# A change to a kernel

A Trainium2 kernel in raw Bass. Each change is traced through the code before it is run; then its result is given, and at the end why.

## The inputs

From the reference program:

~~~python
D_MODEL = 2048
BATCH = 1
SEQ = 512
DEPTH = 2
N_MIXERS = 2
N_ATTN_LAYERS = (DEPTH + 1) // 2
N_LRU_LAYERS = DEPTH // 2
HEAD_DIM = 64
N_HEADS = D_MODEL // HEAD_DIM
N_KV_HEADS = N_HEADS // 8
GROUP = N_HEADS // N_KV_HEADS
WINDOW = 128
BLOCK = 128
Q_W = N_HEADS * HEAD_DIM
KV_W = N_KV_HEADS * HEAD_DIM
ATTN_IN_W = Q_W + 2 * KV_W + Q_W
LRU_W = D_MODEL
LRU_BLOCK_W = 256
N_LRU_BLOCKS = LRU_W // LRU_BLOCK_W
CONV_W = 4
C_RG = 8.0
LRU_IN_W = 2 * LRU_W
NORM_EPS = 1e-6
MASK_VALUE = -1e30
kernel_name = "hybrid_swa_sink_rglru_interleaved"
_drawn_inputs = setup_inputs
def setup_inputs(seed: int = 0) -> dict:
    key = jax.random.key(seed)
    ks = jax.random.split(key, 16)
    f32 = jnp.float32
    nrm = lambda k, shape, fan_in: jax.random.normal(k, shape, f32) * (fan_in ** -0.5)
    x = jax.random.normal(ks[0], (BATCH, SEQ, D_MODEL), f32)
    norm_pre = 1.0 + 0.05 * jax.random.normal(ks[1], (DEPTH, D_MODEL), f32)
    norm_post = 1.0 + 0.05 * jax.random.normal(ks[2], (DEPTH, D_MODEL), f32)
    attn_w_in = nrm(ks[3], (N_ATTN_LAYERS, D_MODEL, ATTN_IN_W), D_MODEL)
    attn_w_out = nrm(ks[4], (N_ATTN_LAYERS, Q_W, D_MODEL), Q_W)
    attn_sinks = 0.5 * jax.random.normal(ks[5], (N_ATTN_LAYERS, N_HEADS), f32)
    lru_w_in = nrm(ks[6], (N_LRU_LAYERS, D_MODEL, LRU_IN_W), D_MODEL)
    lru_conv_w = nrm(ks[7], (N_LRU_LAYERS, CONV_W, LRU_W), CONV_W)
    lru_conv_b = 0.01 * jax.random.normal(ks[8], (N_LRU_LAYERS, LRU_W), f32)
    lru_w_a = nrm(ks[9], (N_LRU_LAYERS, N_LRU_BLOCKS, LRU_BLOCK_W, LRU_BLOCK_W), LRU_BLOCK_W)
    lru_b_a = 0.01 * jax.random.normal(ks[10], (N_LRU_LAYERS, N_LRU_BLOCKS, LRU_BLOCK_W), f32)
    lru_w_x = nrm(ks[11], (N_LRU_LAYERS, N_LRU_BLOCKS, LRU_BLOCK_W, LRU_BLOCK_W), LRU_BLOCK_W)
    lru_b_x = 0.01 * jax.random.normal(ks[12], (N_LRU_LAYERS, N_LRU_BLOCKS, LRU_BLOCK_W), f32)
    u = jax.random.uniform(ks[13], (N_LRU_LAYERS, LRU_W), f32, 0.9, 0.999)
    a0 = u ** (1.0 / C_RG)
    lru_lambda = jnp.log(a0) - jnp.log1p(-a0)
    lru_w_out = nrm(ks[14], (N_LRU_LAYERS, LRU_W, D_MODEL), LRU_W)
    return {
        "x": x, "norm_pre": norm_pre, "norm_post": norm_post,
        "attn_w_in": attn_w_in, "attn_w_out": attn_w_out, "attn_sinks": attn_sinks,
        "lru_w_in": lru_w_in, "lru_conv_w": lru_conv_w, "lru_conv_b": lru_conv_b,
        "lru_w_a": lru_w_a, "lru_b_a": lru_b_a, "lru_w_x": lru_w_x, "lru_b_x": lru_b_x,
        "lru_lambda": lru_lambda, "lru_w_out": lru_w_out,
    }
def setup_inputs(seed=0):
    import zlib
    import numpy as np
    out = dict(_drawn_inputs(seed))
    spreads = {}
    factors = {'attn_sinks': 3.428, 'lru_b_a': 50.218, 'lru_b_x': 24.845}
    for name, (base, spread) in spreads.items():
        noise = np.random.default_rng([zlib.crc32(name.encode()), seed]).standard_normal(out[name].shape)
        drawn = base * np.exp(spread * noise) if base else spread * noise
        out[name] = __import__('jax').numpy.asarray(drawn.astype(out[name].dtype))
    for name, factor in factors.items():
        out[name] = (out[name] * factor).astype(out[name].dtype)
    return out
~~~

## The kernel

This version passes the check below. Parts that the changes do not touch are left out, as marked.

~~~python
from contextlib import ExitStack
import concourse.bass as bass
from concourse import mybir
F32 = mybir.dt.float32
F32R = mybir.dt.float32r
ALU = mybir.AluOpType
ACT = mybir.ActivationFunctionType
AX_X = mybir.AxisListType.X
ds = bass.ds
P = 128
SEQ = 512
D = 2048
KT = D // P
ST = SEQ // P
HEAD = 64
# ... lines 16 to 18 left out
CHUNKS = D // 256
# ... lines 20 to 24 left out
DEPTH = 4
LRU_DEPTH = 3
U_V, U_K, U_Q = 0, 4, 8
U_ATT = 12
U_O1 = U_ATT + 8 * CHUNKS - 4
U_LRU = U_O1 + 40
U_O2 = U_LRU + 9 * CHUNKS
UNITS = U_O2 + 40
# ... lines 33 to 38 stand in the diff
def t_index(c, b, k):
    return 7 * c + (0 if b == 0 else 2 * b - 1 + k)
# ... lines 41 to 49 stand in the diff
        if slot(v) == slot(u):
            n += 16
            if U_LRU <= v < U_O2 and (v - U_LRU) % 9 == 8:
                n += 16
    return n
def build(nc, x, norm_pre, norm_post, w_in, w_out, sinks, l_in, conv_w, conv_b, w_a, b_a, w_x, b_x,
          lam, l_out, out):
    ctx = ExitStack()
    with ctx:
        base = (nc.sbuf_base + 63) // 64 * 64
        cursor = [base]
        def place(name, shape, dt, at=None):
# ... lines 62 to 64 left out
            if at is None:
                at = cursor[0]
                cursor[0] += (size + 31) // 32 * 32
            return nc.alloc_sbuf_tensor_at(name, shape, dt, offset=at)
        def sem(name):
            return ctx.enter_context(nc.semaphore(name))
        u_hi = place("u_hi", [P, KT, SEQ], F32R)
        u_lo = place("u_lo", [P, KT, SEQ], F32R)
# ... lines 73 to 84 left out
        eps = place("eps", [P, 1], F32)
        stat = place("stat", [P, 128], F32)
# ... lines 87 to 96 left out
        K = 1024
        gain_pre = place("gain_pre", [P, D], F32, y_at)
        un = place("un", [P, 2, D], F32, y_at + 8 * K)
# ... lines 100 to 127 left out
        bank = [ctx.enter_context(nc.psum_tensor(f"bank{i}", [P, 512], F32)) for i in range(8)]
        x_landed = [sem(f"x_landed{i}") for i in range(ST)]
        small_landed = sem("small_landed")
        row_landed = sem("row_landed")
        gain_spread = sem("gain_spread")
        gain_kept = sem("gain_kept")
# ... lines 134 to 136 left out
        raw_landed = [sem(f"raw_landed{i}") for i in range(DEPTH)]
        hi_done = sem("hi_done")
        lo_done = sem("lo_done")
        weights_used = sem("weights_used")
        consts_ready = sem("consts_ready")
# ... lines 142 to 145 left out
        sq_done = sem("sq_done")
        root_done = sem("root_done")
        sum_done = sem("sum_done")
        rstd_done = sem("rstd_done")
        scaled_done = sem("scaled_done")
        hg_done = sem("hg_done")
        h_ready = sem("h_ready")
        un_ready = sem("un_ready")
        u_turned = sem("u_turned")
        u_hi_done = sem("u_hi_done")
        u_lo_done = sem("u_lo_done")
# ... lines 157 to 164 left out
        gate_ready = sem("gate_ready")
# ... lines 166 to 190 left out
        xb_proj = sem("xb_proj")
# ... lines 192 to 211 left out
        LAM, B_A, B_X, CONV_B, CONV_W = 0, 16, 32, 48, 64
# ... lines 213 to 218 left out
        def _(sp):
            def load(s, u, free_after, src, parts=1):
                if free_after is not None:
                    sp.wait_ge(lo_done, free_after)
                dst = raw[:, s, :].rearrange("p (k n) -> p k n", n=src[0].shape[2])
                at = 0
                for part in src:
                    k = part.shape[1]
                    sp.dma_start(dst[:, at:at + k, :], part).then_inc(raw_landed[s], 16)
# ... lines 228 to 245 left out
            for v, r0, n in rows:
                sp.dma_start(vec_rows[r0:r0 + n * KT, :], v).then_inc(small_landed, 16)
# ... lines 248 to 288 left out
            for st in range(ST):
                for half in range(2):
                    sp.wait_ge(h_ready, 4 * (ST + st) + 2 * half + 2)
                    cols = slice(half * D // 2, (half + 1) * D // 2)
                    sp.dma_start(out[st * P:(st + 1) * P, cols], h[:, st, cols]).then_inc(stored, 16)
            sp.wait_ge(stored, 32 * ST)
        @block.gpsimd
        def _(pool):
            nc.gpsimd.memset(ones_row[:], 1.0).then_inc(consts_ready, 1)
            nc.gpsimd.memset(ident[:], 0.0).then_inc(consts_ready, 1)
            nc.gpsimd.memset(mask[:], 0.0).then_inc(consts_ready, 1)
            nc.gpsimd.memset(eps[:], EPS).then_inc(consts_ready, 1)
            pool.wait_ge(consts_ready, 4)
            nc.gpsimd.affine_select(out=ident[:], in_=ident[:], compare_op=ALU.not_equal, fill=1.0, base=0,
                                    pattern=[[-1, P]], channel_multiplier=1).then_inc(consts_ready, 1)
            nc.gpsimd.affine_select(out=mask[:], in_=mask[:], compare_op=ALU.is_ge, fill=MASKED, base=-1,
                                    pattern=[[1, 2 * P]], channel_multiplier=-1).then_inc(consts_ready, 1)
            pool.wait_ge(consts_ready, 6)
            nc.gpsimd.affine_select(out=mask[:], in_=mask[:], compare_op=ALU.is_ge, fill=MASKED, base=P,
                                    pattern=[[-1, 2 * P]], channel_multiplier=1).then_inc(consts_ready, 1)
            nc.gpsimd.memset(stat[:, 127:128], 0.0).then_inc(mix_ready, 1)
            nc.gpsimd.memset(stat[:, 125:126], 0.0).then_inc(ix_done, 1)
            def gate_mix(c):
                pool.wait_ge(pv_read, 4 * c + 4)
                pool.wait_ge(gate_ready, c + 2)
# ... lines 314 to 323 left out
            pool.dma_start(gain_pre[:], norm_pre[1:2, :].to_broadcast([P, D])).then_inc(pre2_landed, 16)
            pool.wait_ge(pre2_landed, 16)
            for st in range(ST):
                if st >= 2:
                    pool.wait_ge(u_turned, 4 * (ST + st - 1))
                for j in range(4):
                    cols = slice(512 * j, 512 * j + 512)
                    pool.wait_ge(h_ready, 4 * st + j + 1)
                    nc.gpsimd.tensor_tensor(un[:, st % 2, cols], h[:, st, cols], gain_pre[:, cols], ALU.mult)\
                        .then_inc(hg_done, 1)
                if st < 2:
                    pool.dma_start(x_again[st][:], x[(st + 2) * P:(st + 3) * P, :]).then_inc(again_landed[st], 16)
            def lru_product(j):
                pool.wait_ge(i_done, j + 1)
                nc.gpsimd.tensor_tensor(ig[:], ig[:], xc[:], ALU.mult).then_inc(ix_done, 1)
# ... lines 339 to 344 left out
        def _(act):
            def split_hi(s, u, landed_at, used):
                act.wait_ge(raw_landed[s], landed_at)
                if used is not None:
                    act.wait_ge(weights_used, used)
# ... lines 350 to 381 stand in the diff
            for t in range(2):
                for half in range(2):
                    nc.scalar.activation(kc[64 * half:64 * half + 64, 2 * t + 1, :],
                                         bank[4 + t][64:128, :], ACT.Copy).then_inc(k_kept, 1)
            def kg_build(c, group):
                act.wait_ge(k_kept, 8)
                nc.scalar.activation(kg_hi[:], kc[:, group, :], ACT.Copy).then_inc(kg_hi_done, 1)
            def v_build(c, group):
                act.wait_ge(v_kept, 4)
                nc.scalar.activation(v_both[:, :, 0:HEAD], vc[:, :, ds(group * HEAD, HEAD)], ACT.Copy)\
                    .then_inc(v_hi_done, 1)
            def q_kept(c):
                for t in range(2):
                    if t == 0:
                        act.wait_ge(q_proj, c + 1)
                    else:
                        act.wait_ge(weights_used, U_Q + 4 + 8 * c)
                    for odd in range(2):
                        rows = slice(HEAD * odd, HEAD * odd + HEAD)
                        nc.scalar.activation(q_both[rows, 2 * t + odd, :], bank[t][rows, :], ACT.Copy,
                                             scale=HEAD ** -0.5).then_inc(q_hi_done, 1)
# ... lines 403 to 420 left out
            def att_slot(c, s):
                for step in ATT_STEPS.get(s, ()):
                    if step[0] == "T":
# ... lines 424 to 427 left out
                        nc.scalar.activation(pt_hi[:, k, :], bank[6][:], ACT.Copy).then_inc(pt_hi_done, 1)
                    elif step[0] == "V":
                        act.wait_ge(pv_done, 4 * c + step[1] + 1)
                        nc.scalar.activation(pv_low[:], bank[7][HEAD:P, :], ACT.Copy).then_inc(pv_low_kept, 1)
# ... lines 432 to 434 left out
            def mix_split(layer, w):
                act.wait_ge(lmix_ready if layer else mix_ready, w + (1 if layer else 2))
                act.wait_ge(weights_used, (U_O2 - 1 if layer else U_O1) - 3 + w // 2)
                nc.scalar.activation(u_hi[:, 2 * w:2 * w + 2, :], mix[:, 2 * w:2 * w + 2, :], ACT.Copy)\
                    .then_inc(mix_hi, 1)
            def att_body(c, last):
                for s in range(8 if last else 16):
# ... lines 442 to 451 left out
                    if s == 8 or (last and s == 7):
                        act.wait_ge(mix_ready, c + 1)
                        for t in range(2):
                            if t == 0:
                                act.wait_ge(gate_proj, c + 1)
                            else:
                                act.wait_ge(weights_used, U_ATT + 4 + 8 * c)
# ... lines 459 to 469 left out
            def squares(layer, st, n):
                u0 = U_O2 if layer else U_O1
                if isinstance(n, int) and n == 3:
                    if st % 2:
                        act.wait_ge(weights_used, u0 + 24 + 8 * (st // 2) + 8)
                    else:
                        act.wait_ge(o_done, 11 * layer + 10 + st // 2)
                elif st == ST - 1:
                    act.wait_ge(weights_used, u0 + 8 * n + 8)
                else:
                    act.wait_ge(o_done, 11 * layer + 3 * n + st + 1)
                nc.scalar.activation(dump[:], bank[st][:], ACT.Square,
                                     accum_out=stat[:, ds(8 + 4 * st + n, 1)]).then_inc(o_squared, 1)
                act.wait_ge(o_squared, 16 * layer + 4 * n + st + 1)
            def root(kind, st):
                n = root_count(kind, st)
# ... lines 486 to 491 stand in the diff
                    nc.scalar.activation(dump[:], h[:, st, 512 * j:512 * j + 512], ACT.Square,
# ... lines 493 to 499 stand in the diff
                    if p == 5:
                        mix_split(layer, 7)
                    split(u0 + p + 3)
                with act.Fori(1, 3) as n:
                    for p in range(8):
                        if p == 0:
                            for st in range(ST):
                                squares(layer, st, n - 1)
                        u = u0 + 8 * n + p + 3
                        s = (u0 + p + 3) % DEPTH
                        split_hi(s, u, 32 * n + landed(u0 + 8 + p + 3) - 32, u - DEPTH + 1)
                for half in range(2):
                    for p in range(8):
                        u = u0 + 24 + 8 * half + p + 3
                        if half == 0 and p == 0:
                            for st in range(ST):
                                squares(layer, st, 2)
                        if half == 1 and p == 0:
                            squares(layer, 0, 3)
                            squares(layer, 1, 3)
                        if u < (U_LRU + 3 if layer == 0 else UNITS):
                            split(u)
                        if half == 1 and p in (0, 3):
                            st = p // 3
# ... lines 524 to 548 stand in the diff
                        split(U_LRU + 4 + 9 * j + p + 2)
                        return
                    u = U_LRU + 4 + 9 * j + p + 2
                    s = (4 + p + 2) % LRU_DEPTH
                    k0 = landed(U_LRU + 4 + p + 2)
                    per = landed(U_LRU + 13 + p + 2) - k0
                    split_hi(s, u, k0 + per * j, u - LRU_DEPTH + 1)
# ... lines 556 to 559 left out
                for t in range(2):
                    if t == 0:
                        act.wait_ge(xb_proj, j + 1)
                    else:
                        act.wait_ge(weights_used, U_LRU + 4 + 9 * j)
                    nc.scalar.activation(xc[:, t, :], bank[t][:], ACT.Identity, bias=column(CONV_B, t),
                                         scale=column(CONV_W + 3 * KT, t)).then_inc(conv_begun, 1)
                next_split(0)
                act.wait_ge(conv_tap, 6 * j + 6)
                nc.scalar.activation(xc_hi[:], xc[:], ACT.Copy).then_inc(xc_hi_done, 1)
# ... lines 570 to 572 left out
                for t in range(2):
                    if t == 0 and not last:
                        act.wait_ge(lgate_proj, j + 1)
                    else:
                        act.wait_ge(weights_used, U_LRU + 8 + 9 * j)
# ... lines 578 to 583 left out
                for t in range(2):
                    act.wait_ge(ri_proj, 3 * j + t + 1)
                    nc.scalar.activation(rg[:, t, :], bank[4 + t][:], ACT.Sigmoid, bias=column(B_A, t))\
                        .then_inc(r_done, 1)
                for t in range(2):
                    if t == 0:
                        act.wait_ge(ri_proj, 3 * j + 3)
                    else:
                        act.wait_ge(weights_used, U_LRU + 9 + 9 * j)
                    ins = nc.scalar.activation(ig[:, t, :], bank[6 + t][:], ACT.Sigmoid, bias=column(B_X, t))
                ins.then_inc(i_done, 1)
                act.wait_ge(r_done, 2 * j + 2)
                for t in range(2):
                    nc.scalar.activation(rg[:, t, :], rg[:, t, :], ACT.Tanh, scale=sp4[:, ds(2 * j + t, 1)])\
                        .then_inc(t_done, 1)
                if not last:
# ... lines 600 to 612 stand in the diff
            def split_lo(s, u):
                dve.wait_ge(hi_done, u + 1)
                nc.vector.tensor_tensor(w_lo[:, s, :], raw[:, s, :], w_hi[:, s, :].bitcast(F32), ALU.subtract)\
# ... lines 616 to 624 stand in the diff
                    nc.vector.tensor_tensor(at, bank[4 + j][:].rearrange("p (k s) -> p k s", k=4),
                                            u_hi[:, 4 * j:4 * j + 4, st * P:(st + 1) * P].bitcast(F32),
                                            ALU.subtract).then_inc(u_lo_done, 1)
            def reciprocal_root(kind, st, column):
                n = root_count(kind, st)
                rstd = stat[:, 40 + n:41 + n]
                dve.wait_ge(root_done, n)
                nc.vector.reciprocal(rstd, stat[:, column:column + 1]).then_inc(rstd_done, 1)
                dve.wait_ge(rstd_done, n)
# ... lines 634 to 655 stand in the diff
                if b < NB - 1:
                    dve.wait_ge(v_proj, b + 1)
                else:
                    dve.wait_ge(weights_used, U_V + 4)
                nc.vector.tensor_scalar(vc[:, b, :], bank[b][:, 0:KV_W], 0.5, None, ALU.mult).then_inc(v_kept, 1)
            norm_turned(2)
            norm_x(3)
            norm_turned(3)
            for b in range(NB - 1):
                keep_values(b)
            split(U_K)
            keep_values(NB - 1)
            for j in range(1, 7):
                split(U_K + j)
            dve.wait_ge(weights_used, U_K + 4)
# ... lines 671 to 704 left out
            def q_kept(c):
                for hd in range(4):
# ... lines 707 to 709 left out
                    nc.vector.scalar_tensor_tensor(out=q_both[low, hd, :], in0=bank[hd // 2][high, :],
                                                   scalar=HEAD ** -0.5, in1=q_both[high, hd, :].bitcast(F32),
                                                   op0=ALU.mult, op1=ALU.subtract).then_inc(q_lo_done, 1)
            kg_build(0, 0)
            v_build(0, 0)
            split(U_Q + 3)
            dve.wait_ge(vec_turned, 1)
            nc.vector.tensor_copy(vec[:], bank[6][:, 0:P]).then_inc(vec_ready, 1)
            dve.wait_ge(vec_ready, 1)
            nc.vector.scalar_tensor_tensor(out=soft[:, 0, :], in0=lamv, scalar=-1.0, in1=lamv,
                                           op0=ALU.mult, op1=ALU.min).then_inc(soft_step, 1)
            nc.vector.tensor_scalar(nsink[:], nsink[:], -1.0, None, ALU.mult).then_inc(soft_step, 1)
            split(U_Q + 4)
            softplus()
# ... lines 724 to 730 stand in the diff
                buf = b % 2
                dve.wait_ge(scores_done, e + 1)
                for t in range(2):
                    nc.vector.tensor_tensor(
                        probs[:, buf, 2 * t:2 * t + 2, 0:w],
                        bank[4 + t][:].rearrange("p (h k) -> p h k", h=2)[:, :, 0:w],
# ... lines 737 to 742 left out
                nc.vector.scalar_tensor_tensor(out=shift[:, buf, :], in0=row_max[:, buf, :], scalar=-1.0,
                                               in1=nsink[:, ds(4 * c, 4)], op0=ALU.mult, op1=ALU.min)\
# ... lines 745 to 784 left out
            def mix_split(layer, w):
                dve.wait_ge(mix_hi, CHUNKS * layer + w + 1)
                nc.vector.tensor_tensor(u_lo[:, 2 * w:2 * w + 2, :], mix[:, 2 * w:2 * w + 2, :],
                                        u_hi[:, 2 * w:2 * w + 2, :].bitcast(F32), ALU.subtract).then_inc(mix_lo, 1)
            def att_body(c, last):
                for s in range(8 if last else 16):
# ... lines 791 to 798 left out
                    if s == 8 or (last and s == 7):
                        for t in range(2):
                            dve.wait_ge(gate_tanh, 2 * c + t + 1)
                            ins = nc.vector.scalar_tensor_tensor(out=gate[:, t, :], in0=gate[:, t, :], scalar=1.0,
                                                                 in1=bank[2 + t][:], op0=ALU.add, op1=ALU.mult)
                        ins.then_inc(gate_ready, 1)
                if not last:
# ... lines 806 to 811 left out
            def copies(layer, st, n):
                y = h if layer == 0 else y2
                dve.wait_ge(o_squared, 16 * layer + 4 * n + st + 1)
                nc.vector.tensor_tensor(y[:, st, ds(512 * n, 512)], bank[st][:], gain_post[:, ds(512 * n, 512)],
                                        ALU.mult).then_inc(o_copied, 1)
            def total(kind, st, first):
                n = root_count(kind, st)
                nc.vector.tensor_reduce(stat[:, 60 + n:61 + n], stat[:, first:first + 4], AX_X, ALU.add)\
                    .then_inc(sum_done, 1)
            def residual(layer, st):
                kind = "C" if layer else "A"
                rstd = reciprocal_root(kind, st, 80 + root_count(kind, st))
                dve.wait_ge(o_copied, 16 * layer + 13 + st)
                if layer == 0:
                    dve.wait_ge(again_landed[st % 2], 16 * (st // 2 + 1))
                for j in range(4):
                    cols = slice(512 * j, 512 * j + 512)
                    y, other = (y2[:, st, cols], h[:, st, cols]) if layer else (h[:, st, cols], x_again[st % 2][:, cols])
# ... lines 830 to 843 stand in the diff
                    if p == 5:
                        mix_split(layer, 7)
                    split(u0 + p + 3)
                dve.wait_ge(post_landed, 16 * (layer + 1))
                with dve.Fori(1, 3) as n:
                    for p in range(8):
                        if p == 0:
                            for st in range(ST):
                                copies(layer, st, n - 1)
                        split_lo((u0 + p + 3) % DEPTH, u0 + 8 * n + p + 3)
                for half in range(2):
                    for p in range(8):
                        u = u0 + 24 + 8 * half + p + 3
                        if half == 0 and p == 0:
                            for st in range(ST):
                                copies(layer, st, 2)
                        if half == 1 and p == 0:
                            copies(layer, 0, 3)
                            copies(layer, 1, 3)
                        if u < (U_LRU + 3 if layer == 0 else UNITS):
                            split(u)
                        if half == 1 and p in (0, 3):
# ... lines 866 to 892 stand in the diff
                    split_lo((4 + p + 2) % LRU_DEPTH if not last else slot(U_LRU + 4 + 9 * j + p + 2),
                             U_LRU + 4 + 9 * j + p + 2)
                dve.wait_ge(conv_begun, 2 * j + 2)
                for back in (1, 2, 3):
                    if back > 1:
                        dve.wait_ge(conv_tap, 6 * j + 2 * back - 2)
                    for t in range(2):
                        nc.vector.scalar_tensor_tensor(
                            out=xc[:, t, back:SEQ], in0=bank[t][:, 0:SEQ - back],
                            scalar=vec[:, ds(CONV_W + (3 - back) * KT + 2 * j + t, 1)], in1=xc[:, t, back:SEQ],
                            op0=ALU.mult, op1=ALU.add).then_inc(conv_tap, 1)
# ... lines 904 to 908 left out
                silu = lgate_last if last else lgate
                for t in range(2):
                    dve.wait_ge(lgate_tanh, 2 * j + t + 1)
                    nc.vector.scalar_tensor_tensor(out=silu[:, t, :], in0=silu[:, t, :], scalar=1.0,
                                                   in1=bank[2 + t][:], op0=ALU.add, op1=ALU.mult)\
                        .then_inc(lgate_ready, 1)
                next_split(4)
                if last:
                    for w in range(3):
# ... lines 918 to 929 stand in the diff
                nc.vector.tensor_tensor(bt[:], bt[:], decay[:], ALU.mult).then_inc(b_step, 1)
                dve.wait_ge(b_step, 2 * j + 1)
                nc.vector.tensor_scalar(decay[:], decay[:], 2.0, -1.0, ALU.mult, ALU.add).then_inc(a_done, 1)
                if not last:
                    next_split(7)
                dve.wait_ge(ix_done, j + 2)
                nc.vector.tensor_tensor(bt[:], bt[:], ig[:], ALU.mult).then_inc(b_step, 1)
                dve.wait_ge(a_done, j + 1)
                dve.wait_ge(b_step, 2 * j + 2)
                for t in range(2):
                    nc.vector.tensor_tensor_scan(rg[:, t, :], decay[:, t, :], bt[:, t, :], 0.0, ALU.mult, ALU.add)\
                        .then_inc(scan_done, 1)
                if not last:
                    next_split(8)
                dve.wait_ge(scan_done, 2 * j + 2)
                dve.wait_ge(lgate_ready, 2 * j + 2)
                nc.vector.scalar_tensor_tensor(out=mix[:, ds(2 * j, 2), :], in0=rg[:], scalar=0.5, in1=silu[:],
                                               op0=ALU.mult, op1=ALU.mult).then_inc(lmix_ready, 1)
# ... lines 948 to 954 stand in the diff
            def weights(s):
                return (w_hi[:, s, :].rearrange("p (k n) -> p k n", n=256),
                        w_lo[:, s, :].rearrange("p (k n) -> p k n", n=256))
            def three(out_ap, lhs_hi, lhs_lo, rhs_hi, rhs_lo, start, stop, shared=False):
                pe.matmul(out_ap, lhs_hi, rhs_hi, start=start, stop=False, skip_group_check=shared)
                pe.matmul(out_ap, lhs_hi, rhs_lo, start=False, stop=False, skip_group_check=shared)
                return pe.matmul(out_ap, lhs_lo, rhs_hi, start=False, stop=stop, skip_group_check=shared)
            def project_half(s, part, tile, half):
                hi, lo = weights(s)
                tokens = slice(256 * half, 256 * half + 256)
                for kk in range(4):
# ... lines 966 to 983 stand in the diff
                        pe.wait_ge(u_lo_done, g - 3)
                    for k in range(4):
                        ins = pe.transpose(bank[4 + j][:, k * P:(k + 1) * P],
                                           un[:, m % 2, (4 * j + k) * P:(4 * j + k + 1) * P], ident[:])
                    ins.then_inc(u_turned, 1)
            pe.wait_ge(consts_ready, 7)
            pe.wait_ge(row_landed, 16)
# ... lines 991 to 1003 stand in the diff
                        kt = 4 * j + kk
                        ins = three(bank[st][:, 0:KV_W], u_hi[:, kt, cols], u_lo[:, kt, cols], hi[:, kk, :],
                                    lo[:, kk, :], kt == 0, kt == KT - 1)
                    if st == ST - 1:
# ... lines 1008 to 1013 stand in the diff
                    ins = project(slot(U_K + j), j, 4, tile)
                ins.then_inc(weights_used, 1)
            pe.wait_ge(small_landed, 16 * 6)
            pe.transpose(bank[6][:, 0:P], vec_rows[:], ident[:]).then_inc(vec_turned, 1)
            pe.wait_ge(v_kept, 4)
            for j in range(4):
                pe.wait_ge(lo_done, U_Q + j + 1)
                for tile in range(2):
                    ins = project(slot(U_Q + j), j, 0, tile)
                    if tile:
                        ins.then_inc(weights_used, 1)
                    elif j == 3:
                        ins.then_inc(q_proj, 1)
            def scores(c, b):
# ... lines 1028 to 1034 left out
                for hd in range(4):
                    q = q_both[:, hd, b * P:(b + 1) * P]
                    at = bank[4 + hd // 2][:, 2 * P * (hd % 2):2 * P * (hd % 2) + 2 * P]
# ... lines 1038 to 1040 left out
            def turn_probs(c, b, k):
# ... lines 1042 to 1045 left out
                at = 0 if b == 0 else k * P
# ... lines 1047 to 1069 left out
            def att_body(c, last):
                for p in range(4 if last else 8):
                    pe.wait_ge(lo_done, U_ATT + 8 * c + p + 1)
                    gates = p < 4
                    if p == 0:
                        pe.wait_ge(gate_ready, c + 1)
                    if p == 4:
                        pe.wait_ge(q_lo_done, 4 * c + 4)
                    for tile in range(2):
                        ins = project(p % DEPTH, p % 4, 2 if gates else 0, tile)
                        if tile:
                            ins.then_inc(weights_used, 1)
# ... lines 1082 to 1087 left out
            def out_unit(s, p, tiles, done):
                hi = w_hi[:, s, :].rearrange("p (k n) -> p k n", n=512)
                lo = w_lo[:, s, :].rearrange("p (k n) -> p k n", n=512)
                for st in tiles:
                    cols = slice(st * P, (st + 1) * P)
                    for kk in range(2):
                        kt = 2 * p + kk
                        ins = three(bank[st][:], u_hi[:, kt, cols], u_lo[:, kt, cols], hi[:, kk, :], lo[:, kk, :],
                                    kt == 0, kt == KT - 1)
                    if st == tiles[-1]:
                        ins.then_inc(weights_used, 1)
# ... lines 1099 to 1101 left out
            def out_phase(layer, u0):
                b0 = 16 * layer
                for p in range(8):
                    pe.wait_ge(lo_done, u0 + p + 1)
                    pe.wait_ge(mix_lo, CHUNKS * layer + p + 1)
                    def attention(st, p=p):
                        if layer == 0 and p == 0 and st == 1:
                            pe.wait_ge(gate_ready, CHUNKS + 1)
# ... lines 1110 to 1112 left out
                with pe.Fori(1, 3) as n:
                    for p in range(8):
                        pe.wait_ge(lo_done, u0 + 8 * n + p + 1)
                        if p == 0:
                            pe.wait_ge(o_copied, b0 + 4 * n - 3)
                        def copied(st, p=p):
                            if p == 0 and st < ST - 1:
                                pe.wait_ge(o_copied, b0 + 4 * n - 3 + st + 1)
                        out_unit((u0 + p) % DEPTH, p, range(ST), copied)
                for half in range(2):
                    for p in range(8):
                        pe.wait_ge(lo_done, u0 + 24 + 8 * half + p + 1)
                        if p == 0:
                            pe.wait_ge(o_copied, b0 + 10 + 2 * half)
                        out_unit((u0 + p) % DEPTH, p, range(2 * half, 2 * half + 2), lambda st: None)
                        if layer == 0 and half == 1 and p in (5, 7):
# ... lines 1129 to 1149 stand in the diff
                    s = (4 + p) % LRU_DEPTH
                    pe.wait_ge(lo_done, U_LRU + 4 + 9 * j + p + 1)
                    if p == 4:
                        pe.wait_ge(xc_lo_done, j + 1)
                        hi, lo = weights(s)
                        for g in range(2):
                            for tile in range(2):
                                cols = slice(tile * P, (tile + 1) * P)
                                for kk in range(2):
                                    ins = three(bank[4 + 2 * g + tile][:], hi[:, 2 * g + kk, cols],
                                                lo[:, 2 * g + kk, cols], xc_hi[:, kk, :], xc_lo[:, kk, :],
                                                kk == 0, kk == 1)
                                if g and tile:
                                    ins.then_inc(weights_used, 1)
# ... lines 1164 to 1169 left out
                    for tile in range(2):
                        ins = project(s, p if gates else p - 5, 2 if gates else 0, tile)
                        if tile:
                            ins.then_inc(weights_used, 1)
                        elif p in (3, 8):
                            ins.then_inc(lgate_proj if gates else xb_proj, 1)
# ... lines 1176 to 1210 left out
~~~

## The check

Each version is built for the chip and then run in the instruction-level simulator with its race detector on. The run must end, and the outputs must be finite and agree with the reference within bounds. A version can fail by a data race, a semaphore race, a deadlock, NaN or inf, wrong values, a read of memory that it has not written, or a refusal by the build. The simulator fills memory that was never written with NaN and refuses most reads of bytes that still belong to an earlier tile. The race detector takes semaphore waits and drains, with what follows from them, as order. Queue order serves between TensorE's matmuls and transposes, except in the row-tile case below; on another engine it does not order a compute instruction's write after an earlier compute instruction's read, whatever the distance. It also counts as data races, when nothing orders them, two engines on one PSUM bank and 32-partition quadrant, reads included; two matmuls from different row tiles of one tiling mode into one bank and quadrant; and two Pool instructions in which different Q7 cores both read or both write the same 16 partitions, the cores being counted from each operand's start partition. A wait on an engine's compute instruction covers its earlier compute instructions. Most reads of SBUF or PSUM bytes last written under another tensor's name are refused, padding included.

## Change 1, to the kernel above

~~~diff
--- before.py
+++ after.py
@@ -33,6 +33,7 @@
 ATT_STEPS = {1: [("S", 0)], 3: [("S", 1)], 5: [("T", 0, 1)], 6: [("V", 0), ("S", 2)], 7: [("T", 1, 0)],
              8: [("T", 1, 1)], 9: [("V", 1), ("S", 3)], 10: [("T", 2, 0)], 11: [("T", 2, 1)], 12: [("V", 2)],
              13: [("T", 3, 0)], 14: [("T", 3, 1)], 15: [("V", 3)]}
+EARLY = 2
 ROOTS = ([("x", st) for st in range(4)]
          + [("A", 0), ("B", 0), ("A", 1), ("B", 1), ("A", 2), ("A", 3), ("B", 2), ("B", 3)]
          + [("C", st) for st in range(4)])
@@ -41,9 +42,9 @@
 def root_count(kind, st):
     return ROOTS.index((kind, st)) + 1
 def depth(u):
-    return DEPTH if u < U_LRU or u > U_O2 + 2 else LRU_DEPTH
+    return DEPTH if u < U_LRU + 4 or u > U_O2 + 2 else LRU_DEPTH
 def slot(u):
-    return (u - U_LRU) % LRU_DEPTH if U_LRU <= u < U_O2 else u % DEPTH
+    return (u - U_LRU) % LRU_DEPTH if U_LRU + 4 <= u < U_O2 else u % DEPTH
 def landed(u):
     n = 0
     for v in range(u + 1):
@@ -350,32 +351,36 @@
                 nc.scalar.activation(w_hi[:, s, :], raw[:, s, :], ACT.Copy).then_inc(hi_done, 1)
             def split(u):
                 split_hi(slot(u), u, landed(u), u - depth(u) + 1 if u >= depth(u) else None)
-            def norm_turned(m):
+            def norm_turned(m, groups=range(4)):
                 st = m % ST
-                for j in range(4):
+                for j in groups:
                     g = 4 * m + j
                     act.wait_ge(u_turned, g + 1)
                     nc.scalar.activation(u_hi[:, 4 * j:4 * j + 4, st * P:(st + 1) * P],
                                          bank[4 + j][:].rearrange("p (k s) -> p k s", k=4), ACT.Copy)\
                         .then_inc(u_hi_done, 1)
-            act.wait_ge(consts_ready, 7)
-            for j in range(4):
-                act.wait_ge(gain_spread, j + 1)
-                nc.scalar.activation(gain_pre[:, 512 * j:512 * j + 512], bank[j][:], ACT.Copy)\
-                    .then_inc(gain_kept, 1)
-            for st in range(ST):
+            def norm_root(st):
                 act.wait_ge(x_landed[st], 16)
                 nc.scalar.activation(square[:], h[:, st, :], ACT.Square, accum_out=stat[:, 2 * st:2 * st + 1])\
                     .then_inc(sq_done, 1)
                 act.wait_ge(sq_done, st + 1)
                 nc.scalar.activation(stat[:, 2 * st + 1:2 * st + 2], stat[:, 2 * st:2 * st + 1], ACT.Sqrt,
                                      bias=eps[:, 0:1], scale=1.0 / D).then_inc(root_done, 1)
-                if st < 2:
-                    split(U_V + 2 * st)
-                    split(U_V + 2 * st + 1)
-                if st:
-                    norm_turned(st - 1)
-            norm_turned(ST - 1)
+            act.wait_ge(consts_ready, 4)
+            nc.scalar.activation(stat[:, 124:125], eps[:, 0:1], ACT.Sqrt)
+            norm_root(0)
+            split(U_V)
+            norm_turned(0, range(2))
+            split(U_V + 1)
+            norm_turned(0, range(2, 4))
+            norm_root(1)
+            split(U_V + 2)
+            split(U_V + 3)
+            norm_turned(1)
+            norm_root(2)
+            norm_turned(2)
+            norm_root(3)
+            norm_turned(3)
             for j in range(7):
                 split(U_K + j)
             act.wait_ge(weights_used, U_K + 4)
@@ -486,6 +491,13 @@
                 act.wait_ge(sum_done, n - ST)
                 nc.scalar.activation(stat[:, 80 + n:81 + n], stat[:, 60 + n:61 + n], ACT.Sqrt,
                                      bias=eps[:, 0:1], scale=1.0 / D).then_inc(root_done, 1)
+            def scale(st):
+                n = root_count("B", st)
+                act.wait_ge(rstd_done, n)
+                for j in range(4):
+                    at = un[:, st % 2, 512 * j:512 * j + 512]
+                    act.wait_ge(hg_done, 4 * st + j + 1)
+                    nc.scalar.activation(at, at, ACT.Copy, scale=stat[:, 40 + n:41 + n]).then_inc(un_ready, 1)
             def residual_squares(st):
                 for j in range(4):
                     act.wait_ge(h_ready, 4 * st + j + 1)
@@ -493,7 +505,7 @@
                                          accum_out=stat[:, 100 + 4 * st + j:101 + 4 * st + j]).then_inc(sq_done, 1)
                     act.wait_ge(sq_done, ST + 4 * st + j + 1)
             def out_phase(layer, u0, extra):
-                for p in range(8):
+                for p in range(EARLY * layer, 8):
                     extra(p)
                     if p < 4:
                         mix_split(layer, p + 3)
@@ -524,25 +536,38 @@
                             root("C" if layer else "A", st)
                             if layer == 0:
                                 residual_squares(st)
+                        if layer == 0 and half == 1 and p in (1, 4):
+                            root("B", p // 4)
                         if layer == 0 and half == 1 and p in (2, 5):
-                            root("B", p // 5)
-                            norm_turned(ST + p // 5)
+                            scale(p // 5)
+                        if layer == 0 and half == 1 and p == 4:
+                            norm_turned(ST)
                 squares(layer, 2, 3)
                 squares(layer, 3, 3)
                 root("C" if layer else "A", 2)
                 root("C" if layer else "A", 3)
                 if layer == 0:
-                    for st in (2, 3):
-                        residual_squares(st)
-                    for st in (2, 3):
-                        root("B", st)
-                        norm_turned(ST + st)
+                    norm_turned(ST + 1)
+                    split(U_LRU + 3)
+                    residual_squares(2)
+                    root("B", 2)
+                    scale(2)
+                    residual_squares(3)
+                    root("B", 3)
+                    norm_turned(ST + 2)
+                    scale(3)
+                    norm_turned(ST + 3)
             def att_tail(p):
                 for s in (8 + 2 * p, 9 + 2 * p):
                     att_slot(CHUNKS - 1, s)
             out_phase(0, U_O1, att_tail)
-            for p in range(3):
+            for p in range(1, 3):
                 split(U_LRU + p + 3)
+            def early_output_splits(steps):
+                split(U_O2 + 2)
+                for p in range(steps):
+                    mix_split(1, p + 3)
+                    split(U_O2 + p + 3)
             def lru_body(j, last):
                 def next_split(p):
                     if last:
@@ -600,13 +625,14 @@
                     next_split(5)
                 act.wait_ge(t_done, 2 * j + 2)
                 nc.scalar.activation(bt[:], rg[:], ACT.Sqrt, scale=4.0).then_inc(root_t_done, 1)
+                if last:
+                    early_output_splits(EARLY)
                 if not last:
                     for p in (6, 7, 8):
                         next_split(p)
             with act.Fori(0, CHUNKS - 1) as j:
                 lru_body(j, False)
             lru_body(CHUNKS - 1, True)
-            split(U_O2 + 2)
             out_phase(1, U_O2, lambda p: None)
         @block.vector
         def _(dve):
@@ -616,9 +642,9 @@
                     .then_inc(lo_done, 1)
             def split(u):
                 split_lo(slot(u), u)
-            def norm_turned(m):
+            def norm_turned(m, groups=range(4)):
                 st = m % ST
-                for j in range(4):
+                for j in groups:
                     g = 4 * m + j
                     at = u_lo[:, 4 * j:4 * j + 4, st * P:(st + 1) * P]
                     dve.wait_ge(u_hi_done, g + 1)
@@ -634,22 +660,31 @@
                 return rstd
             def norm_x(st):
                 if st == 0:
-                    dve.wait_ge(gain_kept, 4)
+                    keep_gain(0)
                 rstd = reciprocal_root("x", st, 2 * st + 1)
                 if st >= 2:
                     dve.wait_ge(u_turned, 4 * (st - 1))
                 for j in range(4):
                     cols = slice(512 * j, 512 * j + 512)
+                    if st == 0:
+                        if j:
+                            keep_gain(j)
+                        dve.wait_ge(gain_kept, j + 1)
                     nc.vector.scalar_tensor_tensor(out=un[:, st % 2, cols], in0=h[:, st, cols], scalar=rstd,
                                                    in1=gain_pre[:, cols], op0=ALU.mult, op1=ALU.mult)\
                         .then_inc(un_ready, 1)
-            split(0)
+            def keep_gain(j):
+                dve.wait_ge(gain_spread, j + 1)
+                nc.vector.tensor_copy(gain_pre[:, 512 * j:512 * j + 512], bank[j][:]).then_inc(gain_kept, 1)
+            nc.vector.memset(stat[:, 126:127], 0.0).then_inc(gate_ready, 1)
             norm_x(0)
-            split(1)
-            norm_turned(0)
-            split(2)
+            split(U_V)
+            norm_turned(0, range(2))
+            split(U_V + 1)
+            norm_turned(0, range(2, 4))
             norm_x(1)
-            split(3)
+            split(U_V + 2)
+            split(U_V + 3)
             norm_turned(1)
             norm_x(2)
             def keep_values(b):
@@ -724,7 +759,6 @@
             split(U_Q + 5)
             split(U_Q + 6)
             q_kept(0)
-            nc.vector.memset(stat[:, 126:127], 0.0).then_inc(gate_ready, 1)
             def mask_max(c, b):
                 e = 4 * c + b
                 w = P if b == 0 else 2 * P
@@ -830,14 +864,11 @@
                     nc.vector.scalar_tensor_tensor(out=h[:, st, cols], in0=y, scalar=rstd, in1=other,
                                                    op0=ALU.mult, op1=ALU.add).then_inc(h_ready, 1)
             def next_norm(st):
-                rstd = reciprocal_root("B", st, 80 + root_count("B", st))
-                for j in range(4):
-                    at = un[:, st % 2, 512 * j:512 * j + 512]
-                    dve.wait_ge(hg_done, 4 * st + j + 1)
-                    nc.vector.tensor_scalar(at, at, rstd, None, ALU.mult).then_inc(un_ready, 1)
-                norm_turned(ST + st)
+                dve.wait_ge(sq_done, ST + 4 * st + 4)
+                total("B", st, 100 + 4 * st)
+                reciprocal_root("B", st, 80 + root_count("B", st))
             def out_phase(layer, u0, extra):
-                for p in range(8):
+                for p in range(EARLY * layer, 8):
                     extra(p)
                     if p < 4:
                         mix_split(layer, p + 3)
@@ -866,27 +897,30 @@
                             st = p // 3
                             total("C" if layer else "A", st, 8 + 4 * st)
                             residual(layer, st)
-                        if layer == 0 and half == 1 and p in (2, 5):
-                            st = p // 5
-                            dve.wait_ge(sq_done, ST + 4 * st + 4)
-                            total("B", st, 100 + 4 * st)
-                            next_norm(st)
+                        if layer == 0 and half == 1 and p in (1, 4):
+                            next_norm(p // 4)
+                        if layer == 0 and half == 1 and p == 4:
+                            norm_turned(ST)
                 copies(layer, 2, 3)
                 copies(layer, 3, 3)
                 total("C" if layer else "A", 2, 16)
                 total("C" if layer else "A", 3, 20)
+                if layer == 0:
+                    norm_turned(ST + 1)
+                    split(U_LRU + 3)
                 residual(layer, 2)
+                if layer == 0:
+                    next_norm(2)
                 residual(layer, 3)
                 if layer == 0:
-                    for st in (2, 3):
-                        dve.wait_ge(sq_done, ST + 4 * st + 4)
-                        total("B", st, 100 + 4 * st)
-                        next_norm(st)
+                    next_norm(3)
+                    norm_turned(ST + 2)
+                    norm_turned(ST + 3)
             def att_tail(p):
                 for s in (8 + 2 * p, 9 + 2 * p):
                     att_slot(CHUNKS - 1, s)
             out_phase(0, U_O1, att_tail)
-            for p in range(3):
+            for p in range(1, 3):
                 split(U_LRU + p + 3)
             def lru_body(j, last):
                 def next_split(p):
@@ -918,12 +952,17 @@
                         mix_split(1, w)
                 dve.wait_ge(t_done, 2 * j + 2)
                 nc.vector.tensor_scalar(decay[:], rg[:], 1.0, None, ALU.add).then_inc(one_plus_t, 1)
-                if not last:
+                if last:
+                    split(U_O2 + 2)
+                else:
                     next_split(5)
                 dve.wait_ge(one_plus_t, j + 1)
                 for t in range(2):
                     nc.vector.reciprocal(decay[:, t, :], decay[:, t, :]).then_inc(q_recip, 1)
-                    if t == 0 and not last:
+                    if last:
+                        mix_split(1, t + 3)
+                        split(U_O2 + t + 3)
+                    elif t == 0:
                         next_split(6)
                 dve.wait_ge(q_recip, 2 * j + 2)
                 dve.wait_ge(root_t_done, j + 1)
@@ -948,7 +987,6 @@
             with dve.Fori(0, CHUNKS - 1) as j:
                 lru_body(j, False)
             lru_body(CHUNKS - 1, True)
-            split(U_O2 + 2)
             out_phase(1, U_O2, lambda p: None)
         @block.tensor
         def _(pe):
@@ -966,18 +1004,19 @@
                     kt = 4 * part + kk
                     cols = slice(tile * P, (tile + 1) * P)
                     ins = three(bank[tile][:, tokens], hi[:, kk, cols], lo[:, kk, cols], u_hi[:, kt, tokens],
-                                u_lo[:, kt, tokens], kt == 0 and half == 0, False, shared=True)
+                                u_lo[:, kt, tokens], kt == 0 and half == 0, kt == KT - 1 and half == 1,
+                                shared=True)
                 return ins
-            def project(s, part, banks, tile, shared=False):
+            def project(s, part, banks, tile):
                 hi, lo = weights(s)
                 for kk in range(4):
                     kt = 4 * part + kk
                     cols = slice(tile * P, (tile + 1) * P)
                     ins = three(bank[banks + tile][:], hi[:, kk, cols], lo[:, kk, cols], u_hi[:, kt, :],
-                                u_lo[:, kt, :], kt == 0, kt == KT - 1, shared)
+                                u_lo[:, kt, :], kt == 0, kt == KT - 1)
                 return ins
-            def turn(m):
-                for j in range(4):
+            def turn(m, groups=range(4)):
+                for j in groups:
                     g = 4 * m + j
                     pe.wait_ge(un_ready, g + 1)
                     if g >= 4:
@@ -991,13 +1030,12 @@
             for j in range(4):
                 pe.matmul(bank[j][:], ones_row[:], gain_row[:, 512 * j:512 * j + 512], start=True, stop=True)\
                     .then_inc(gain_spread, 1)
+            turn(0)
+            pe.wait_ge(gain_kept, 4)
             for st in range(ST):
-                turn(st)
-                pe.wait_ge(u_lo_done, 4 * st + 4)
-                if st == 0:
-                    pe.wait_ge(gain_kept, 4)
                 cols = slice(st * P, (st + 1) * P)
                 for j in range(4):
+                    pe.wait_ge(u_lo_done, 4 * st + j + 1)
                     pe.wait_ge(lo_done, U_V + j + 1)
                     hi, lo = weights(slot(U_V + j))
                     for kk in range(4):
@@ -1008,6 +1046,8 @@
                         ins.then_inc(weights_used, 1)
                     elif j == 3:
                         ins.then_inc(v_proj, 1)
+                    if j and st < ST - 1:
+                        turn(st + 1, range(j - 1, j) if j < 3 else range(2, 4))
             for j in range(4):
                 pe.wait_ge(lo_done, U_K + j + 1)
                 for tile in range(2):
@@ -1129,21 +1169,21 @@
                             turn(ST + (p - 5) // 2)
             pe.wait_ge(q_lo_done, 4 * CHUNKS)
             out_phase(0, U_O1)
-            pe.wait_ge(u_lo_done, 4 * (ST + 2))
-            for j in range(3):
+            for j in range(4):
+                pe.wait_ge(u_lo_done, 4 * (ST + 1) + j + 1)
                 pe.wait_ge(lo_done, U_LRU + j + 1)
                 for tile in range(2):
                     project_half(slot(U_LRU + j), j, tile, 0)
-                if j:
-                    turn(ST + 1 + j)
-            pe.wait_ge(u_lo_done, 8 * ST)
-            for j in range(3):
+                if j >= 2:
+                    turn(ST + j)
+            for j in range(4):
+                pe.wait_ge(u_lo_done, 4 * (2 * ST - 1) + j + 1)
                 for tile in range(2):
                     ins = project_half(slot(U_LRU + j), j, tile, 1)
-                ins.then_inc(weights_used, 1)
-            pe.wait_ge(lo_done, U_LRU + 4)
-            project(slot(U_LRU + 3), 3, 0, 0, shared=True).then_inc(xb_proj, 1)
-            project(slot(U_LRU + 3), 3, 0, 1, shared=True).then_inc(weights_used, 1)
+                    if tile:
+                        ins.then_inc(weights_used, 1)
+                    elif j == 3:
+                        ins.then_inc(xb_proj, 1)
             pe.wait_ge(o_copied, 16)
             def lru_body(j, last):
                 for p in range(5 if last else 9):
~~~

### Trace

1. The diff, hunk by hunk.
 - `EARLY = 2`; `ROOTS` stands as context, unaltered.
 - `depth` and `slot`: units U_LRU..U_LRU+3 now rotate over four slots.
 - ACT start: `norm_turned` takes groups, `norm_root` is new, the gain copies leave ACT, and a warm-up Sqrt writes `stat[:, 124:125]`.
 - ACT `scale(st)`: the in-place scaling of `un` moves here from DVE, incrementing `un_ready`.
 - ACT `out_phase` and tail: roots B at p 1 and 4, scales at p 2 and 5, new tail order with `split(U_LRU + 3)`; `early_output_splits` in the last LRU body.
 - DVE start: `keep_gain` copies banks 0-3 to `gain_pre`; the `gate_ready` memset comes earlier.
 - DVE `next_norm` now holds the total and the reciprocal; the tail is reordered; the last LRU body takes early splits.
 - PE: V loop interleaved with `turn` groups, real stop flags, and a four-unit half projection before the LRU body.

2. Slots. With CHUNKS = 8, U_O1 = 12 + 64 - 4 = 72, U_LRU = 112, U_O2 = 184. Units 112 to 115 take slots 0 to 3. Unit 116 takes 4 % 3 = 1, with depth 3, so it waits `weights_used` 114, which covers unit 113 of slot 1. Unit 117 takes slot 2 and waits 115, covering unit 114. Unit 118 takes slot 0 and waits 116, beyond unit 112. Does the loop formula agree? `(4 + p + 2) % LRU_DEPTH` against (6 + 9j + p) % 3: equal for every j. Unit 187 takes slot 3, last held by 115, and waits 184. The rotation closes on the printed lines; SP's load lines for these units are left out.

3. Start on ACT and Pool. Is `eps` written before the Sqrt that reads it? `consts_ready` reaches 4 only with all four memsets, since Pool itself waits for 4 before its next increment; the `eps` memset is among them. Column 124 is read by no printed line.

4. Start on DVE and PE, for a cycle. PE spreads gain to banks 0-3 and calls `turn(0)`, which needs `un_ready` 1 to 4. DVE `keep_gain(0)` needs `gain_spread` 1, the reciprocal needs `root_done` 1 from `norm_root(0)`, and `gain_kept` is awaited for each column block. PE then waits `gain_kept` 4 before V overwrites banks 0-3, so DVE's bank reads are ordered. For st = 0, j = 1, PE's `turn(1, range(0, 1))` needs `un_ready` 5 from `norm_x(1)`. DVE reaches that after splits 0 and 1 and both halves of `norm_turned(0)`, all fed by ACT and the earlier turns. Unit j = 2 needs `lo_done` 3, which comes after `norm_x(1)`. At j = 3, groups 2 and 3 of the next tile are turned; `norm_turned(1)` follows. In the middle trip, `norm_x(2)` waits `u_turned` 4, long met. The last tile turns nothing further. No cycle here.

5. Output phase of layer 0, half 1: the numbering of roots. `root_count` gives x0..x3 = 1..4, A0 = 5, B0 = 6, A1 = 7, B1 = 8, A2 = 9, A3 = 10, B2 = 11, B3 = 12. ACT runs `root` A0 at p 0, B0 at p 1, A1 at p 3, B1 at p 4. DVE runs `residual(layer, 0)` at p 0, `next_norm(0)` at p 1, `residual` 1 at p 3, `next_norm(1)` at p 4. `rstd_done` climbs 5, 6, 7, 8 in that order, each equal to its n. `scale(0)` waits 6 and `scale(1)` waits 8. These agree.

6. Tail of layer 0. ACT: `root` A2, then A3, so `root_done` is 10 at most after them; their `sum_done` needs are 5 and 6. DVE issues `total` A2 and A3, giving 5 and 6. Next, both engines do `norm_turned(ST + 1)` and split unit 115; PE's `turn(5)` at p = 7 supplies it, using `scale(1)`. Unit 115 waits `weights_used` 112, met when unit 111 ends.

7. DVE then runs `residual(layer, 2)`. `reciprocal_root("A", 2, ...)` has n = 9: `root_done` 9 is met, the reciprocal increments `rstd_done` from 8 to 9, and `dve.wait_ge(rstd_done, n)` passes. It releases `h_ready` for ACT's `residual_squares(2)`.

8. Does the next DVE step keep the numbering? The new line order is `residual(layer, 2)`, `next_norm(2)`, `residual(layer, 3)`. `next_norm(2)` waits `sq_done` 4 + 8 + 4 = 16, met by ACT. `total("B", 2, 108)` takes `sum_done` to 7; ACT's `root("B", 2)` waits 11 - 4 = 7 and takes `root_done` to 11. In `reciprocal_root("B", 2, 91)`, n = 11: `dve.wait_ge(root_done, n)` passes, and the reciprocal takes `rstd_done` from 9 to 10. Then `dve.wait_ge(rstd_done, n)` asks for 11. The missing increment belongs to A3, whose reciprocal is inside `residual(layer, 3)`, later on the same DVE queue.

9. Could another increment supply it? The visible `rstd_done` increment is the reciprocal in `reciprocal_root`. In the old order, residual 2, residual 3, B2, B3 gave exactly 9, 10, 11, 12, so one increment per root made every wait exact, and the diff adds none. An additional hidden increment would shift that exact bookkeeping; nothing printed suggests one. The wait therefore stands in front of its own supplier.

10. Who else stops? ACT's `scale(2)` waits `rstd_done` 11 through `act.wait_ge(rstd_done, n)`, so it stops too. PE's `turn(6)` at j = 2 waits `un_ready` 25, which only `scale(2)` raises. SP's final stores wait `h_ready` values that layer 1 would bring. The Trainium skill, on hangs, names unsatisfiable semaphore waits as a kernel-level cause; this is one.

11. The later places, briefly. In the last LRU body ACT issues units 186, 187, 188 and mix splits 3 and 4 in the same order as before, after its Sqrt. DVE moves its share ahead of the reciprocals; `mix_split(1, 3)` and `(1, 4)` depend on `lmix_ready` 4 and 5 from finished chunks, so no cycle appears. Whether `w_lo` slot 3 shares bytes with a live LRU buffer rests on omitted placements, and the run stops before that point. PE's half projection sets start only at kt 0, half 0, and stop at kt 15, half 1; that is consistent for the bank group.

12. Weighing. Steps 2 to 7 find nothing met earlier. The stall in step 8 does not depend on timing: DVE waits for `rstd_done` 11 with only ten reciprocals issued, on every schedule. The forecast is a deadlock in the tail of the first output phase.

Verdict before the run: it deadlocks (chance of passing: 3 in 100).

### Result

The version deadlocked.

~~~text
DeadlockException: Deadlock detected!
simulate(): machine quiescent with 9 timeline(s) still parked — deadlock:
  Core 0: DVE waits for an instruction of its own.
  The program has branches, so an instruction said to be still to come may never run.
  Core 0: DVE is stuck at I-2692 (EventSemaphore, just before kernel.py:658): rstd_done (Sem127) is 10 and must be >= 11. DVE I-2693 (Reciprocal, kernel.py:658) would add 1, but comes 1 instruction after this wait, on the same engine; 5 more instructions would add to it.
  Core 0: PL is stuck at I-663 (TensorTensor, kernel.py:333): h_ready (Sem130) is 12 and must be >= 13. DVE I-2697 (TensorScalarPtr, kernel.py:864) would add 1, but comes 3 instructions after I-2692, where DVE is stuck; 19 more instructions would add to it.
  Core 0: ACT is stuck at I-1377 (EventSemaphore, just before kernel.py:500): rstd_done (Sem127) is 10 and must be >= 11. DVE I-2693 (Reciprocal, kernel.py:658) would add 1, but comes 1 instruction after I-2692, where DVE is stuck; 5 more instructions would add to it.
  Core 0: SP is stuck at I-6241 (FusedRegOps, just before kernel.py:228): lo_done (Sem117) is 116 and must be >= 117. DVE I-2723 (TensorTensor, kernel.py:641) would add 1, but comes 18 instructions after I-2692, where DVE is stuck; 45 more instructions would add to it.
  Core 0: PE is stuck at I-4979 (Even
~~~

## Trying a fix

Step 8 found this fault: DVE's own wait at I-2692 is the B2 one, `rstd_done` 10 against 11, ahead of A3's reciprocal. Lines 333, 500 and 228 (Pool, ACT, SP) wait behind it. PE's line is cut. Roots, totals and numbering must follow A2, B2, A3, B3.

~~~diff
--- before.py
+++ after.py
@@ -36,5 +36,5 @@
 EARLY = 2
 ROOTS = ([("x", st) for st in range(4)]
-         + [("A", 0), ("B", 0), ("A", 1), ("B", 1), ("A", 2), ("A", 3), ("B", 2), ("B", 3)]
+          + [("A", 0), ("B", 0), ("A", 1), ("B", 1), ("A", 2), ("B", 2), ("A", 3), ("B", 3)]
          + [("C", st) for st in range(4)])
 def t_index(c, b, k):
@@ -546,5 +546,6 @@
                 squares(layer, 3, 3)
                 root("C" if layer else "A", 2)
-                root("C" if layer else "A", 3)
+                if layer:
+                    root("C", 3)
                 if layer == 0:
                     norm_turned(ST + 1)
@@ -552,4 +553,5 @@
                     residual_squares(2)
                     root("B", 2)
+                    root("A", 3)
                     scale(2)
                     residual_squares(3)
@@ -905,5 +907,6 @@
                 copies(layer, 3, 3)
                 total("C" if layer else "A", 2, 16)
-                total("C" if layer else "A", 3, 20)
+                if layer:
+                    total("C", 3, 20)
                 if layer == 0:
                     norm_turned(ST + 1)
@@ -912,4 +915,5 @@
                 if layer == 0:
                     next_norm(2)
+                    total("A", 3, 20)
                 residual(layer, 3)
                 if layer == 0:
~~~

B2 becomes 10 and A3 becomes 11. DVE's totals reach `sum_done` 5 to 8, ACT's roots `root_done` 9 to 12 and DVE's reciprocals `rstd_done` 9 to 12, all in the order A2, B2, A3, B3. `root("A", 3)` waits only for a total issued after B2's reciprocal, so no cycle appears. Layer 1 keeps its order. The first fault may have hidden one in the stop flags, the early splits or omitted placements; a pass is still likelier. Chance of passing: 77 in 100.

The patched version passed the check.

The patched tail of layer 0 numbers and issues its roots in the order A2, B2, A3, B3, and the pass bears out that this removes the deadlock; the patched version was not run on a chip. The patch cures the fault and keeps `next_norm(2)` before `residual(layer, 3)`. It gives up the early `total` and `root` of A3: in layer 0 both now follow B2's. Half 1 already issued its roots in table order, so nothing else needed mending. No run tested the hunks apart.

## Why change 1 failed

The deciding rule comes from the code and the message: an engine held at a wait cannot issue the later instruction that would satisfy it. Before the change, DVE issued its reciprocals in the order of `ROOTS`, which kept each exact wait behind its own increment. The change put B2's wait for 11 ahead of A3's reciprocal, while `ROOTS` still gave A3 the number 10. On a chip the same wait could not be met; the Trainium skill on debugging hangs lists unsatisfiable semaphore waits as a cause (not run).

The trace in hindsight. Step 8, with step 9's check for another supplier, decided it.

Step 6 stands on recount: `root_done` is 10 after A2 and A3, and their `sum_done` needs are 9 - 4 = 5 and 10 - 4 = 6. Step 8's `total("B", 2, 108)` giving `sum_done` 7 also recounts. Both counts are those of the failing version.

One clause of step 11 is false: "DVE moves its share ahead of the reciprocals" holds only for `split(U_O2 + 2)`; in the loop over `t`, `mix_split(1, t + 3)` and `split(U_O2 + t + 3)` come after that `t`'s reciprocal. Step 10 is also wrong about where SP stops: the message shows SP held before its final stores, at a wait for `lo_done` 117 ahead of a load. The verdict rests on neither.

Step 2 rested partly on SP's omitted load lines; step 11 left open the omitted placement of `w_lo` slot 3. The failing run ended before the last LRU body. The patched version keeps those lines, so its pass settles both for the simulator only.

To carry over. When a change reorders calls that share one counted semaphore, and each waits for a count fixed by a table such as `ROOTS`, list the increments in the new issue order and check that none stands behind a wait that needs it.
